# Layer-1 router folding and expert guess moved from the SSM channel loop into the first MoE layer

A Trainium2 kernel in raw Bass, reviewed for correctness before it was run.

## The reference

~~~python
import math
import jax, jax.numpy as jnp
from jax import lax
import numpy as np
D_MODEL = 1024
BATCH = 1
SEQ = 256
DEPTH = 2
N_A_LAYERS = DEPTH // 2
N_B_LAYERS = DEPTH - N_A_LAYERS
DN_ALPHA = (2 * DEPTH) ** 0.25
DN_BETA = (8 * DEPTH) ** -0.25
LN_EPS = 1e-5
SSM_EXPAND = 2
SSM_D_INNER = SSM_EXPAND * D_MODEL
SSM_HEAD_DIM = 64
SSM_HEADS = SSM_D_INNER // SSM_HEAD_DIM
SSM_GROUPS = 4
SSM_STATE = 128
SSM_CONV = 4
SSM_CHUNK = 128
SSM_CONV_DIM = SSM_D_INNER + 2 * SSM_GROUPS * SSM_STATE
SSM_IN_DIM = SSM_D_INNER + SSM_CONV_DIM + SSM_HEADS
ATTN_HEAD_DIM = 64
ATTN_GROUPS = ((128, 1, 6), (512, 4, 5), (2048, 16, 5))
ATTN_HEADS = sum(g[2] for g in ATTN_GROUPS)
ATTN_WIDTH = ATTN_HEADS * ATTN_HEAD_DIM
ATTN_BLOCK = 128
N_BUCKETS = 32
MAX_DISTANCE = 2048
MOE_GROUPS = 4
MOE_EXPERTS_PER_GROUP = 8
MOE_TOP_K = 2
MOE_D_FF = 512
kernel_name = 'yoco_ssd_dilated_attn_hmoe'
def layer_norm(x, g, b):
    xf = x.astype(jnp.float32)
    mu = jnp.mean(xf, -1, keepdims=True)
    var = jnp.mean(jnp.square(xf - mu), -1, keepdims=True)
    return ((xf - mu) * lax.rsqrt(var + LN_EPS) * g.astype(jnp.float32) + b.astype(jnp.float32)).astype(x.dtype)
def causal_depthwise_conv(u, w, b):
    k, c = w.shape
    out = lax.conv_general_dilated(u, w[:, None, :], window_strides=(1,), padding=[(k - 1, 0)],
                                   dimension_numbers=('NWC', 'WIO', 'NWC'), feature_group_count=c)
    return out + b
def ssd_chunked(x, dt, a, bm, cm):
    b, s, h, p = x.shape
    g, n = bm.shape[2], bm.shape[3]
    r = h // g
    c = s // SSM_CHUNK
    xc = (x * dt[..., None].astype(x.dtype)).reshape(b, c, SSM_CHUNK, g, r, p)
    adt = (dt * a).reshape(b, c, SSM_CHUNK, g, r).transpose(0, 1, 3, 4, 2)
    acs = jnp.cumsum(adt, axis=-1)
    bc = bm.reshape(b, c, SSM_CHUNK, g, n)
    cc = cm.reshape(b, c, SSM_CHUNK, g, n)
    tri = np.tril(np.ones((SSM_CHUNK, SSM_CHUNK), dtype=bool))
    decay_in = jnp.exp(jnp.where(tri, acs[..., :, None] - acs[..., None, :], -jnp.inf))
    cb = jnp.einsum('bcign,bcjgn->bcgij', cc, bc)
    y_diag = jnp.einsum('bcgrij,bcjgrp->bcigrp', cb[:, :, :, None] * decay_in, xc)
    decay_states = jnp.exp(acs[..., -1:] - acs)
    states = jnp.einsum('bcjgn,bcgrj,bcjgrp->bcgrpn', bc, decay_states, xc)
    chunk_decay = jnp.exp(acs[..., -1])
    def step(carry, inp):
        st, dec = inp
        return carry * dec[..., None, None] + st, carry
    _, prev = lax.scan(step, jnp.zeros_like(states[:, 0]),
                       (jnp.swapaxes(states, 0, 1), jnp.swapaxes(chunk_decay, 0, 1)))
    prev = jnp.swapaxes(prev, 0, 1)
    y_off = jnp.einsum('bcign,bcgrpn,bcgri->bcigrp', cc, prev, jnp.exp(acs))
    return (y_diag + y_off).reshape(b, s, h, p)
def mamba2_mixer(h, in_w, conv_w, conv_b, dt_bias, a_log, d_skip, norm_w, out_w):
    bsz, s, _ = h.shape
    gn = SSM_GROUPS * SSM_STATE
    zxbcdt = h @ in_w
    z = zxbcdt[..., :SSM_D_INNER]
    xbc = zxbcdt[..., SSM_D_INNER:SSM_D_INNER + SSM_CONV_DIM]
    dt_raw = zxbcdt[..., SSM_D_INNER + SSM_CONV_DIM:]
    xbc = jax.nn.silu(causal_depthwise_conv(xbc, conv_w, conv_b))
    xs = xbc[..., :SSM_D_INNER].reshape(bsz, s, SSM_HEADS, SSM_HEAD_DIM)
    bm = xbc[..., SSM_D_INNER:SSM_D_INNER + gn].reshape(bsz, s, SSM_GROUPS, SSM_STATE)
    cm = xbc[..., SSM_D_INNER + gn:].reshape(bsz, s, SSM_GROUPS, SSM_STATE)
    dt = jax.nn.softplus(dt_raw.astype(jnp.float32) + dt_bias.astype(jnp.float32))
    a = -jnp.exp(a_log.astype(jnp.float32))
    y = ssd_chunked(xs, dt, a, bm, cm) + d_skip[:, None] * xs
    y = y.reshape(bsz, s, SSM_D_INNER) * jax.nn.silu(z)
    yg = y.astype(jnp.float32).reshape(bsz, s, SSM_GROUPS, -1)
    yg = yg * lax.rsqrt(jnp.mean(jnp.square(yg), -1, keepdims=True) + LN_EPS)
    y = (yg.reshape(bsz, s, SSM_D_INNER) * norm_w).astype(h.dtype)
    return y @ out_w
def t5_bucket(dist):
    max_exact = N_BUCKETS // 2
    n = np.maximum(dist, 1).astype(np.float64)
    large = max_exact + (np.log(n / max_exact) / np.log(MAX_DISTANCE / max_exact)
                         * (N_BUCKETS - max_exact)).astype(np.int32)
    large = np.minimum(large, N_BUCKETS - 1)
    return np.where(dist < max_exact, dist, large).astype(np.int32)
def dilated_group(q, k, v, bias_tab, window, dil):
    bsz, s, hg, dh = q.shape
    w_sub = window // dil
    l = s // dil
    nb = -(-l // ATTN_BLOCK)
    lp = nb * ATTN_BLOCK
    def split(t):
        return t.reshape(bsz, l, dil, hg, dh)
    qb = jnp.pad(split(q), ((0, 0), (0, lp - l), (0, 0), (0, 0), (0, 0))).reshape(bsz, nb, ATTN_BLOCK, dil, hg, dh)
    def kblocks(t):
        tp = jnp.pad(split(t), ((0, 0), (ATTN_BLOCK, lp - l), (0, 0), (0, 0), (0, 0)))
        tp = tp.reshape(bsz, nb + 1, ATTN_BLOCK, dil, hg, dh)
        return jnp.concatenate([tp[:, :-1], tp[:, 1:]], axis=2)
    kb, vb = kblocks(k), kblocks(v)
    sc = jnp.einsum('bnqrhe,bnkrhe->bnrhqk', qb, kb).astype(jnp.float32) * (ATTN_HEAD_DIM ** -0.5)
    delta = (np.arange(ATTN_BLOCK)[:, None] + ATTN_BLOCK) - np.arange(2 * ATTN_BLOCK)[None, :]
    band = (delta >= 0) & (delta <= w_sub)
    kpos = np.arange(nb)[:, None] * ATTN_BLOCK + np.arange(2 * ATTN_BLOCK)[None, :] - ATTN_BLOCK
    valid = band[None] & (kpos >= 0)[:, None, :]
    bucket = t5_bucket(np.clip(delta, 0, None) * dil)
    bias = jnp.transpose(bias_tab.astype(jnp.float32)[bucket], (2, 0, 1))
    sc = jnp.where(valid[None, :, None, None], sc + bias[None, None, None], -jnp.inf)
    m = jnp.max(sc, -1, keepdims=True)
    pr = jnp.exp(sc - m)
    den = jnp.sum(pr, -1)
    o = jnp.einsum('bnrhqk,bnkrhe->bnqrhe', pr.astype(v.dtype), vb)
    o = o / jnp.transpose(den, (0, 1, 4, 2, 3))[..., None]
    lse = jnp.transpose(m[..., 0] + jnp.log(den), (0, 1, 4, 2, 3))
    o = o.reshape(bsz, lp, dil, hg, dh)[:, :l].reshape(bsz, s, hg, dh)
    lse = lse.reshape(bsz, lp, dil, hg)[:, :l].reshape(bsz, s, hg)
    return o, lse
def dilated_attention(h, q_w, k_sh, v_sh, o_w, rel_bias):
    bsz, s, _ = h.shape
    q = (h @ q_w).reshape(bsz, s, ATTN_HEADS, ATTN_HEAD_DIM)
    outs, lses = [], []
    h0 = 0
    for window, dil, nh in ATTN_GROUPS:
        o, lse = dilated_group(q[:, :, h0:h0 + nh], k_sh[:, :, h0:h0 + nh], v_sh[:, :, h0:h0 + nh],
                               rel_bias[:, h0:h0 + nh], window, dil)
        outs.append(o)
        lses.append(jnp.mean(lse, -1))
        h0 += nh
    n_g = len(ATTN_GROUPS)
    wts = jax.nn.softmax(jnp.stack(lses, -1), -1) * n_g
    o = jnp.concatenate([outs[g] * wts[..., g, None, None] for g in range(n_g)], axis=2)
    return o.reshape(bsz, s, ATTN_WIDTH).astype(h.dtype) @ o_w
def hier_moe(h, group_w, group_b, expert_w, expert_b, gate_w, up_w, down_w):
    bsz, s, d = h.shape
    t = h.reshape(-1, d)
    g_logits = (t @ group_w).astype(jnp.float32) + group_b
    g_prob = jax.nn.softmax(g_logits, -1)
    g_idx = jnp.argmax(g_logits, -1)
    g_val = jnp.take_along_axis(g_prob, g_idx[:, None], -1)
    e_logits = jnp.einsum('nd,gde->nge', t, expert_w).astype(jnp.float32) + expert_b
    e_sel = jnp.take_along_axis(e_logits, g_idx[:, None, None], axis=1)[:, 0]
    top_v, top_i = lax.top_k(e_sel, MOE_TOP_K)
    top_p = jax.nn.softmax(top_v, -1) * g_val
    e_gate = jnp.sum(jax.nn.one_hot(top_i, MOE_EXPERTS_PER_GROUP, dtype=jnp.float32) * top_p[..., None], axis=1)
    gates = jax.nn.one_hot(g_idx, MOE_GROUPS, dtype=jnp.float32)[:, :, None] * e_gate[:, None, :]
    out = jnp.zeros((t.shape[0], d), jnp.float32)
    for g in range(MOE_GROUPS):
        hid = jax.nn.silu(jnp.einsum('nd,edf->nef', t, gate_w[g])) * jnp.einsum('nd,edf->nef', t, up_w[g])
        out = out + jnp.einsum('nef,efd->nd', hid * gates[:, g, :, None].astype(hid.dtype), down_w[g])
    return out.reshape(bsz, s, d).astype(h.dtype)
def setup_inputs(seed: int = 0) -> dict:
    key = jax.random.key(seed)
    ks = jax.random.split(key, 24)
    def nrm(k, shape, scale):
        return jax.random.normal(k, shape, jnp.float32) * scale
    na, nbl, L = N_A_LAYERS, N_B_LAYERS, DEPTH
    G, E, F = MOE_GROUPS, MOE_EXPERTS_PER_GROUP, MOE_D_FF
    x = nrm(ks[0], (BATCH, SEQ, D_MODEL), 1.0)
    ssm_in_w = nrm(ks[1], (na, D_MODEL, SSM_IN_DIM), D_MODEL ** -0.5)
    ssm_conv_w = nrm(ks[2], (na, SSM_CONV, SSM_CONV_DIM), SSM_CONV ** -0.5)
    ssm_conv_b = nrm(ks[3], (na, SSM_CONV_DIM), 0.02)
    dt0 = jnp.exp(jax.random.uniform(ks[4], (na, SSM_HEADS), jnp.float32, math.log(1e-3), math.log(1e-1)))
    ssm_dt_bias = dt0 + jnp.log(-jnp.expm1(-dt0))
    ssm_a_log = jnp.log(jax.random.uniform(ks[5], (na, SSM_HEADS), jnp.float32, 1.0, 16.0))
    ssm_d = 1.0 + nrm(ks[6], (na, SSM_HEADS), 0.1)
    ssm_norm_w = 1.0 + nrm(ks[7], (na, SSM_D_INNER), 0.05)
    ssm_out_w = nrm(ks[8], (na, SSM_D_INNER, D_MODEL), SSM_D_INNER ** -0.5 * DN_BETA)
    kv_w = jnp.concatenate([nrm(ks[9], (D_MODEL, ATTN_WIDTH), D_MODEL ** -0.5),
                            nrm(ks[10], (D_MODEL, ATTN_WIDTH), D_MODEL ** -0.5 * DN_BETA)], axis=1)
    attn_q_w = nrm(ks[11], (nbl, D_MODEL, ATTN_WIDTH), D_MODEL ** -0.5)
    attn_o_w = nrm(ks[12], (nbl, ATTN_WIDTH, D_MODEL), ATTN_WIDTH ** -0.5 * DN_BETA)
    rel_bias = nrm(ks[13], (N_BUCKETS, ATTN_HEADS), 0.5)
    moe_group_w = nrm(ks[14], (L, D_MODEL, G), D_MODEL ** -0.5)
    moe_group_b = nrm(ks[15], (L, G), 0.01)
    moe_expert_w = nrm(ks[16], (L, G, D_MODEL, E), D_MODEL ** -0.5)
    moe_expert_b = nrm(ks[17], (L, G, E), 0.01)
    moe_gate_w = nrm(ks[18], (L, G, E, D_MODEL, F), D_MODEL ** -0.5)
    moe_up_w = nrm(ks[19], (L, G, E, D_MODEL, F), D_MODEL ** -0.5 * DN_BETA)
    moe_down_w = nrm(ks[20], (L, G, E, F, D_MODEL), F ** -0.5 * DN_BETA)
    ln_g = 1.0 + nrm(ks[21], (L, 2, D_MODEL), 0.05)
    ln_b = nrm(ks[22], (L, 2, D_MODEL), 0.02)
    return {'x': x, 'ssm_in_w': ssm_in_w, 'ssm_conv_w': ssm_conv_w, 'ssm_conv_b': ssm_conv_b,
            'ssm_dt_bias': ssm_dt_bias, 'ssm_a_log': ssm_a_log, 'ssm_d': ssm_d, 'ssm_norm_w': ssm_norm_w,
            'ssm_out_w': ssm_out_w, 'kv_w': kv_w, 'attn_q_w': attn_q_w, 'attn_o_w': attn_o_w,
            'rel_bias': rel_bias, 'moe_group_w': moe_group_w, 'moe_group_b': moe_group_b,
            'moe_expert_w': moe_expert_w, 'moe_expert_b': moe_expert_b, 'moe_gate_w': moe_gate_w,
            'moe_up_w': moe_up_w, 'moe_down_w': moe_down_w, 'ln_g': ln_g, 'ln_b': ln_b}
def reference(x, ssm_in_w, ssm_conv_w, ssm_conv_b, ssm_dt_bias, ssm_a_log, ssm_d, ssm_norm_w,
              ssm_out_w, kv_w, attn_q_w, attn_o_w, rel_bias, moe_group_w, moe_group_b,
              moe_expert_w, moe_expert_b, moe_gate_w, moe_up_w, moe_down_w, ln_g, ln_b):
    bsz, s, _ = x.shape
    h = x
    k_sh = v_sh = None
    for i in range(DEPTH):
        if i < N_A_LAYERS:
            mix = mamba2_mixer(h, ssm_in_w[i], ssm_conv_w[i], ssm_conv_b[i], ssm_dt_bias[i],
                               ssm_a_log[i], ssm_d[i], ssm_norm_w[i], ssm_out_w[i])
        else:
            if i == N_A_LAYERS:
                kv = (h @ kv_w).reshape(bsz, s, 2, ATTN_HEADS, ATTN_HEAD_DIM)
                k_sh, v_sh = kv[:, :, 0], kv[:, :, 1]
            j = i - N_A_LAYERS
            mix = dilated_attention(h, attn_q_w[j], k_sh, v_sh, attn_o_w[j], rel_bias)
        h = layer_norm(DN_ALPHA * h + mix, ln_g[i, 0], ln_b[i, 0])
        ffn = hier_moe(h, moe_group_w[i], moe_group_b[i], moe_expert_w[i], moe_expert_b[i],
                       moe_gate_w[i], moe_up_w[i], moe_down_w[i])
        h = layer_norm(DN_ALPHA * h + ffn, ln_g[i, 1], ln_b[i, 1])
    return h
_drawn_inputs = setup_inputs
def setup_inputs(seed=0):
    import zlib
    import numpy as np
    out = dict(_drawn_inputs(seed))
    spreads = {}
    factors = {'ssm_conv_b': 5.473, 'ssm_norm_w': 3.015, 'moe_group_b': 147.679, 'moe_expert_b': 37.006}
    for name, (base, spread) in spreads.items():
        noise = np.random.default_rng([zlib.crc32(name.encode()), seed]).standard_normal(out[name].shape)
        drawn = base * np.exp(spread * noise) if base else spread * noise
        out[name] = __import__('jax').numpy.asarray(drawn.astype(out[name].dtype))
    for name, factor in factors.items():
        out[name] = (out[name] * factor).astype(out[name].dtype)
    return out
~~~

## The kernel before

This version passed the check below.

Parts that the change does not touch are left out, as marked.

~~~python
import numpy as np
import concourse.bass as bass
from concourse import mybir
from contextlib import ExitStack
F32 = mybir.dt.float32
F32R = mybir.dt.float32r
ALU = mybir.AluOpType
ACT = mybir.ActivationFunctionType
AX = mybir.AxisListType
P = 128
D = 1024
S = 256
TB = S // P
KD = D // P
DI = 2048
NH = 32
HD = 64
G = 4
HG = NH // G
AH = 16
AGROUPS = ((0, 6), (6, 5), (11, 5))
E = 32
CAP = 64
NBLK = S // CAP
CAND = E * NBLK
NITEM = 44
assert CAND == P and NITEM >= E + (2 * S - E) // CAP + 5
RING = 6
SLOT = 4096
NSPLIT = 3
WARM = 15
ALPHA = 4.0 ** 0.25
EPS = 1e-5
SCALE = HD ** -0.5
J_IN = 0
J_Z = J_IN + 6
J_OUT = J_Z + 8
J_MOE0 = J_OUT + 8
J_ATT = J_MOE0
J_MOE1 = J_ATT + 16
C_CW, C_CB, C_NW = 0, 96, 120
C_ID, C_TRI, C_STRI, C_ONE, C_IOTA = 136, 264, 392, 520, 648
C_RW = C_IOTA + 64
RC = 40
C_DTW = C_RW + 2 * KD * RC
C_LNG = C_DTW + KD * NH
C_LNB = C_LNG + 4 * KD
C_EXP = C_LNB + 4 * KD
C_THR = C_EXP + 1
C_K = C_THR + 1
C_END = C_K + 1
R_DTB, R_AL, R_DS, R_RB = 0, 32, 64, 96
R_END = R_RB + 2 * RC
def program(nc, x, xT, consts, rows, in_w, out_w, kv_w, q_w, o_w, bias_pack, gate_w, up_w, down_w,
            ln_g, ln_b, out):
    ctx = ExitStack()
    with ctx:
        def sem(name):
            return ctx.enter_context(nc.semaphore(name))
        arena_words = 28400
        with nc.sbuf_tensor("split_ring", [P, RING, SLOT], F32R) as split_ring:
            pass
        ring = ctx.enter_context(nc.sbuf_tensor("ring", [P, RING, SLOT], F32))
        with nc.sbuf_tensor("split_arena", [P, arena_words], F32R) as split_arena:
            pass
        arena = ctx.enter_context(nc.sbuf_tensor("arena", [P, arena_words], F32))
        decay_rows = nc.dram_tensor("decay_rows", (NH, S), F32).ap()
        toeplitz_rows = nc.dram_tensor("toeplitz_rows", (AH, P // 4, 384), F32).ap()
        bank = [ctx.enter_context(nc.psum_tensor(f"bank{i}", [P, 512], F32)) for i in range(8)]
        top = [0]
        def take(n):
            v = arena[:, top[0]:top[0] + n]
            top[0] += n
            assert top[0] <= arena_words
            return v
        cst = take(C_END)
        row = take(R_END)
        h_at = top[0]
        h = take(TB * D).rearrange("p (t d) -> p t d", t=TB)
# ... lines 80 to 85 left out
        stri = cst[:, C_STRI:C_STRI + P]
        ones = cst[:, C_ONE:C_ONE + P]
        iota = cst[:, C_IOTA:C_IOTA + CAP]
        minus_half = take(TB)
# ... lines 90 to 92 left out
        prior = take(64)
        folded = take(2 * RC)
        work = top[0]
        xtok_f = take(TB * DI)
# ... lines 97 to 100 left out
        bcT = take(8 * S).rearrange("p (k s) -> p k s", k=8)
        cbm_flat = take(TB * G * P)
        cbm = cbm_flat.rearrange("p (g c i) -> p c g i", c=TB, g=G)
        dec_flat = take(2 * HG * P)
        btok = take(G * P).rearrange("p (g n) -> p g n", g=G)
# ... lines 106 to 110 left out
        xcm = take(2 * S).rearrange("p (b s) -> p b s", b=2)
        xdt = arena[:, conv_at:conv_at + 4 * S].rearrange("p (c x) -> p c x", c=TB)
        dts = take(10 * TB * NH).rearrange("p (a t h) -> p a t h", a=10, t=TB)
        sq = take(512)
# ... lines 115 to 147 left out
        y_low = split_arena[:, ylow_at:ylow_at + D]
        top[0] = arena_words - 4096
        bias = take(AH * S).rearrange("p (h c) -> p h c", h=AH)
        top[0] = work
# ... lines 152 to 157 left out
        take(KD * S)
        scb = take(2 * 384).rearrange("p (b c) -> p b c", b=2)
        pT = take(2 * 384).rearrange("p (b c) -> p b c", b=2)
        am = take(12 * 32).rearrange("p (a q h) -> p a q h", a=12, q=2)
        lnst2 = take(64)
        aT_high = split_arena[:, top[0]:top[0] + KD * S].rearrange("p (k s) -> p k s", k=KD)
        take(KD * S)
        aT_low = split_arena[:, hT_at:hT_at + KD * S].rearrange("p (k s) -> p k s", k=KD)
        oT_high = split_arena[:, oT_at:oT_at + KD * S].rearrange("p (k s) -> p k s", k=KD)
        oT_low = split_arena[:, kT_at:kT_at + KD * S].rearrange("p (k s) -> p k s", k=KD)
        assert top[0] <= arena_words - 4096 and moe_top <= arena_words - 4096
        small = ctx.enter_context(nc.sbuf_tensor("small", [P, 2, NITEM + 1], mybir.dt.int32))
        idx = ctx.enter_context(nc.sbuf_tensor("idx", [P, 32], mybir.dt.uint32))
        first = ctx.enter_context(nc.sbuf_tensor("first", [P, 2, 2], mybir.dt.int32))
        decays = [arena[:, hT_at:hT_at + KD * S], dec_flat]
        def dec_view(g):
            return decays[g % 2].rearrange("p (r c i) -> p r c i", r=HG, c=TB)
        acs_rows = sq[0:NH, 0:S]
        shifted = cbm_flat[:, 0:KD * RC].rearrange("p (k c) -> p k c", k=KD)
        bp = dec_flat[0:32, 0:384 * 2 + AH]
        trow = dec_flat[0:AH, 1024:1024 + 384]
        w_full = [sem(f"w_full{i}") for i in range(RING)]
        w_second = [sem(f"w_second{i}") for i in range(RING)]
        piece_low = sem("piece_low")
        w_used = sem("w_used")
        w_next = sem("w_next")
        x_in, c_in, r_in, h_in, b_in = (sem(n) for n in ("x_in", "c_in", "r_in", "h_in", "b_in"))
        ln_in = sem("ln_in")
        dve_c, act_c, pool_c = sem("dve_c"), sem("act_c"), sem("pool_c")
        dt_mm, dt_a, dt_b, dt_c, dt_dve, acs_mm, dt_ready = (sem(n) for n in (
            "dt_mm", "dt_a", "dt_b", "dt_c", "dt_dve", "acs_mm", "dt_ready"))
        x_split = sem("x_split")
        w_high, w_low_p, w_low_v = sem("w_high"), sem("w_low_p"), sem("w_low_v")
        ch_mm, ch_seed, ch_conv, ch_silu = sem("ch_mm"), sem("ch_seed"), sem("ch_conv"), sem("ch_silu")
        cb_mm, cb_ready, btok_mm, btok_ready = sem("cb_mm"), sem("cb_ready"), sem("btok_mm"), sem("btok_ready")
        xt_mm, xt_ready = sem("xt_mm"), sem("xt_ready")
        acs_row, acs_out = sem("acs_row"), sem("acs_out")
# ... lines 195 to 202 left out
        mix_mm = sem("mix_mm")
        fold_row, fold_mm = sem("fold_row"), sem("fold_mm")
        warm = sem("warm")
        h_ready = sem("h_ready")
# ... lines 207 to 321 left out
        CH = SLOT // 4
# ... lines 323 to 354 left out
        def _(pe):
# ... lines 356 to 403 left out
            pe.wait_ge(tb_row, 1)
            for t in range(TB):
                mm(bank[7][:, t * NH:(t + 1) * NH], tri, dts[:, 2, t, :], start=True, stop=True)
            mm(bank[7][:, 64:64 + NH], ones, dts[:, 2, 0, :], start=True, stop=True)
            for t in range(TB):
                last = mm(bank[7][0:NH, (t + 1) * P:(t + 2) * P], dts[:, 2, t, :], tri, start=True, stop=True)
            last.then_inc(acs_mm, 1)
            channel_tile(8)
            pe.wait_ge(ch_silu, 8)
            for c in range(TB):
                for g in range(G):
                    last = mm(bank[4 + c][:, g * P:(g + 1) * P], bcT[:, g, c * P:(c + 1) * P],
                              bcT[:, G + g, c * P:(c + 1) * P], start=True, stop=True)
            last.then_inc(cb_mm, 1)
            for g in range(G):
                last = nc.tensor.transpose(bank[6][:, g * P:(g + 1) * P], bcT[:, g, 0:P], ident)
            last.then_inc(btok_mm, 1)
            channel_tile(9)
            pe.wait_ge(fold_row, 2)
            mm(bank[3][:, 0:2 * RC], ones, folded[:, :], start=True, stop=True).then_inc(fold_mm, 1)
            for i in range(10, 24):
                if i == 11:
                    pe.wait_ge(cb_ready, 1)
                    xs_transpose(0)
                if i > 10:
                    xs_transpose(i - 10)
                channel_tile(i)
            def y_transposes(g, first_bank):
                pe.wait_ge(y_ready, g + 1)
                for i in range(4 * g, 4 * g + 4):
                    for t in range(TB):
                        c = (i % 2) * S + t * P
                        last = nc.tensor.transpose(bank[first_bank + (i % 4) // 2][:, c:c + P],
                                                   y[:, g, t, (i % 4) * P:(i % 4 + 1) * P], ident)
                last.then_inc(yT_mm, 1)
            def z_tile(g, t):
                j = J_Z + 2 * g
                if g:
# ... lines 442 to 509 left out
            def router_logits(L, t):
                first_bank = t_bank(2 * L) + 2 * t
                for half in range(2):
# ... lines 513 to 516 left out
                    for k in range(4 * half, 4 * half + 4):
                        c = C_RW + (L * KD + k) * RC
                        last = mm(bank[logit_bank(L)][:, t * RC:(t + 1) * RC], hT[:, k, t * P:(t + 1) * P], cst[:, c:c + RC],
                                  start=k == 0, stop=k == KD - 1)
                last.then_inc(moe[L]["logit"], 1)
# ... lines 522 to 580 left out
            def expert_pair(L, base, q, before, following, halves=False):
# ... lines 582 to 586 left out
                for t in range(TB):
                    last = mm(bank[7][:, S:S + 1], selg[:, t, :], ones[:, 0:1], start=t == 0, stop=t == TB - 1)
                last.then_inc(m["slot_turned"], 1)
                if following:
# ... lines 591 to 627 left out
            def experts(L, base, before):
# ... lines 629 to 634 left out
                mm(b[:, E:2 * E], stri, mask[:, 1, :], start=True, stop=False)
                mm(b[:, E:2 * E], ones, mask[:, 0, :], start=False, stop=True)
                for i in range(NBLK):
                    for t in range(TB):
                        last = mm(b[i * E:(i + 1) * E, 2 * E:2 * E + 1], mask[:, t, :], ones[:, 0:1],
                                  start=t == 0, stop=t == TB - 1)
                last.then_inc(m["rank"], 1)
# ... lines 642 to 654 left out
                def lists(k):
                    if k == 2:
                        pe.wait_ge(m["item"], L + 1)
                        mm(bank[5][0:1, 64:64 + NITEM], cst[:, C_EXP:C_EXP + 1], is_item, start=True, stop=True)
                        mm(bank[5][0:1, 128:128 + NITEM], ones[:, 0:1], is_item, start=True,
                           stop=True).then_inc(m["listed"], 1)
                    if k == 4:
                        pe.wait_ge(m["turnedc"], L + 1)
                        for i in range(2 * TB):
                            last = mm(bank[7][:, i * NITEM:(i + 1) * NITEM], tablesT[:, i * P:(i + 1) * P], is_item,
                                      start=True, stop=True)
                        last.then_inc(m["ranked"], 1)
                gate(L, base, 0, before, between=lists)
                up(L, base, 0, before)
                pe.wait_ge(m["route"], L + 1)
                further = further_pairs(pe, L)
                expert_pair(L, base, 0, before, True, True)
                with pe.Fori(1, further) as q:
                    expert_pair(L, base, q, before, True)
                expert_pair(L, base, further, before, False)
                return further + 1
            turn_normed(0, 1)
            router_logits(0, 1)
            pairs0 = experts(0, J_MOE0, None)
            keep_clock(8, 2)
            normed()
            def project(u):
                kind, n, j, first, last_use = UNITS[u]
                used_up = UNITS[u - 1][4] if u else False
                if u >= 2:
                    pe.wait_ge(att["ev_a"] if u % 2 == 0 else att["ev_v"], (u - 2) // 2 + 1)
                w_high_, w_low_ = high_low(j, KD)
                for n3, (w, a) in enumerate(((w_high_, aT_high), (w_low_, aT_high), (w_high_, aT_low))):
                    if u == 0 and n3 == 2:
                        pe.wait_ge(aT_rest, 4)
                    for k in range(KD):
                        if first and n3 == 0 and k % 2 == 0:
                            pe.wait_ge(piece_low, 28 + 2 * (j - J_ATT) + k // 2 + 1)
                        if u == 0 and n3 == 0 and k % 2 == 0:
                            pe.wait_ge(hT_v if k // 2 % 2 else hT_a, (1 if k // 2 % 2 else 3) + k // 4 + 1)
                        ends = dict(start=n3 == 0 and k == 0, stop=n3 == 2 and k == KD - 1)
                        if kind == "V":
                            last = mm(bank[u % 2][:, :], a[:, k, (n % 2) * P:(n % 2 + 1) * P], w[:, k, :], **ends)
# ... lines 698 to 772 left out
        def _(pool):
            T = nc.gpsimd.tensor_tensor
# ... lines 775 to 777 left out
            for i in range(1, 24):
# ... lines 779 to 782 left out
                if i == 8:
                    pool.wait_ge(tb_row, 1)
                    pool.dma_start(toeplitz_rows, trow.unsqueeze(1).to_broadcast([AH, P // 4, 384])).then_inc(tb_out, 16)
            def state_inputs(g):
                heads = slice(g * HG, (g + 1) * HG)
# ... lines 788 to 793 left out
                T(xw.rearrange("p (r c) -> p r c", r=HG), xtok[:, g, 0, :].rearrange("p (r c) -> p r c", r=HG),
                  dts[:, 7, 0, heads].unsqueeze(2).to_broadcast([P, HG, HD]), ALU.mult).then_inc(xw_ready, 1)
            state_inputs(0)
            for g in range(G):
                if g:
                    pool.wait_ge(y_gated, g)
                for t in range(TB):
                    T(xd[:, t, :].rearrange("p (r c) -> p r c", r=HG),
                      xtok[:, g, t, :].rearrange("p (r c) -> p r c", r=HG),
                      row[:, R_DS + g * HG:R_DS + (g + 1) * HG].unsqueeze(2).to_broadcast([P, HG, HD]),
                      ALU.mult).then_inc(xd_ready, 1)
                for c in range(4):
# ... lines 806 to 858 left out
        def _(act):
            A = nc.scalar.activation
            link = in_order(act, act_c)
            act.dma_start(row[:, :], rows.partition_broadcast(P)).then_inc(r_in, 16)
            act.dma_start(bp[:, :], bias_pack).then_inc(b_in, 16)
            def load_ln(n):
# ... lines 865 to 901 left out
            def dt_steps():
                act.wait_ge(dt_a, 1)
                A(dts[:, 1, :, :], dts[:, 1, :, :], ACT.Exp).then_inc(dt_b, 1)
                act.wait_ge(r_in, 16)
                A(dts[:, 9, 0, :], row[:, R_AL:R_AL + NH], ACT.Exp).then_inc(dt_b, 1)
                act.wait_ge(dt_b, 2)
                A(dts[:, 1, :, :], dts[:, 1, :, :], ACT.Ln, bias=1.0).then_inc(dt_b, 1)
# ... lines 909 to 1109 left out
        def _(dve):
            V = nc.vector
# ... lines 1112 to 1114 left out
            def dt_steps():
                dve.wait_ge(dt_mm, 1)
                dve.wait_ge(r_in, 16)
                link(V.tensor_tensor(dts[:, 0, :, :], bank[6][:, 0:64].rearrange("p (t h) -> p t h", t=TB),
                                     row[:, R_DTB:R_DTB + NH].unsqueeze(1).to_broadcast([P, TB, NH]), ALU.add))
                link(V.tensor_scalar(dts[:, 2, :, :], dts[:, 0, :, :], -1.0, None, ALU.mult))
                V.tensor_tensor(dts[:, 1, :, :], dts[:, 0, :, :], dts[:, 2, :, :], ALU.min).then_inc(dt_a, 1)
                link(V.tensor_scalar(dts[:, 8, :, :], dts[:, 0, :, :], 0.0, None, ALU.max))
            def dt_end():
                dve.wait_ge(dt_b, 3)
                link(V.tensor_tensor(dts[:, 8, :, :], dts[:, 8, :, :], dts[:, 1, :, :], ALU.add))
                V.scalar_tensor_tensor(dts[:, 2, :, :], dts[:, 8, :, :], -1.0,
                                       dts[:, 9, 0:1, :].to_broadcast([P, TB, NH]), ALU.mult,
                                       ALU.mult).then_inc(dt_ready, 1)
                dve.wait_ge(tb_mm, 1)
                V.tensor_tensor(trow[:, :], bank[7][0:AH, 0:384], bp[0:AH, 384:768], ALU.add).then_inc(tb_row, 1)
            def fold_router(L):
                w = cst[:, C_RW + L * KD * RC:C_RW + (L + 1) * KD * RC].rearrange("p (k c) -> p k c", k=KD)
                gain = cst[:, C_LNG + 2 * L * KD:C_LNG + (2 * L + 1) * KD]
                shift = cst[:, C_LNB + 2 * L * KD:C_LNB + (2 * L + 1) * KD]
                link(times(shifted, w, shift.unsqueeze(2).to_broadcast([P, KD, RC])))
                link(V.tensor_reduce(folded[:, L * RC:(L + 1) * RC], shifted.rearrange("p k c -> p c k"), AX.X, ALU.add))
                times(w, w, gain.unsqueeze(2).to_broadcast([P, KD, RC])).then_inc(fold_row, 1)
            def likely_experts(L):
                c = R_RB + L * RC
                score, best = prior[:, 0:E], prior[:, E:E + 8]
                at, same = prior[:, 40:48], prior[:, 48:56]
                link(V.scalar_tensor_tensor(score.rearrange("p (g e) -> p g e", g=G),
                                            row[:, c:c + G].unsqueeze(2).to_broadcast([P, G, 8]), 16.0,
                                            row[:, c + 8:c + RC].rearrange("p (g e) -> p g e", g=G),
                                            ALU.mult, ALU.add))
                link(V.max(best, score))
                link(V.max_index(idx[:, 16:24], best, score))
                link(V.tensor_copy(at, idx[:, 16:24]))
                link(V.tensor_tensor(same[:, 0:1], at[:, 0:1], at[:, 1:2], ALU.is_equal))
                link(V.tensor_tensor(at[:, 1:2], at[:, 1:2], same[:, 0:1], ALU.add))
                link(V.tensor_scalar(same[:, 1:2], at[:, 1:2], E - 0.5, -1.0 * E, ALU.is_gt, ALU.mult))
                link(V.tensor_tensor(at[:, 1:2], at[:, 1:2], same[:, 1:2], ALU.add))
                link(V.tensor_tensor(same[:, 2:4], at[:, 0:2], cst[:, C_K:C_K + 1].to_broadcast([P, 2]),
                                     ALU.is_equal))
                link(V.scalar_tensor_tensor(first_at[:, L:L + 1], same[:, 3:4], 2.0, same[:, 2:3], ALU.mult, ALU.add))
                link(V.scalar_tensor_tensor(threshold[:, L:L + 1], first_at[:, L:L + 1], 1.0e6,
                                            cst[:, C_THR:C_THR + 1], ALU.mult, ALU.add))
                V.tensor_copy(first[:, L, :], at[:, 0:2]).then_inc(moe[L]["first"], 1)
            def times(out, a, b):
                return V.scalar_tensor_tensor(out, a, 1.0, b, ALU.mult, ALU.mult)
            def decay_weights(g):
                for c in range(TB):
                    times(xdt[:, c, :].rearrange("p (r x) -> p r x", r=HG),
                          xtok[:, g, c, :].rearrange("p (r x) -> p r x", r=HG),
                          dts[:, 8, c, g * HG:(g + 1) * HG].unsqueeze(2).to_broadcast([P, HG, HD]))
                dve.wait_ge(dec_exp, g + 1)
                by_head = decays[g % 2].rearrange("p (r s) -> p r s", r=HG)
                times(by_head, by_head, cbm_flat[:, g * S:(g + 1) * S].unsqueeze(1).to_broadcast([P, HG, S])
                      ).then_inc(dec_ready, 1)
            V.memset(xtok_f[:, 0:P + 512], 0.0).then_inc(warm, 1)
            dve.wait_ge(x_split, 1)
            V.tensor_tensor(xT_low, hT[:, :, :], xT_high, ALU.subtract).then_inc(x_split, 1)
            split_low(dve, V, 1, w_low_v)
            for i in range(24):
                if i == 2:
                    dve.wait_ge(c_in, 16)
                    dve.wait_ge(r_in, 16)
                    likely_experts(0)
                    fold_router(0)
                if i == 3:
                    dt_steps()
                if i == 5:
                    dt_end()
                if i == 7:
                    fold_router(1)
                if i == 12:
                    dve.wait_ge(fold_mm, 1)
                    V.tensor_tensor(folded[:, :], bank[3][:, 0:2 * RC], row[:, R_RB:R_RB + 2 * RC], ALU.add)
                if i == 14:
                    likely_experts(1)
                if i == 9:
                    dve.wait_ge(cb_mm, 1)
                    for c in range(TB):
                        ins = V.tensor_tensor(cbm[:, c, :, :], bank[4 + c][:, :].rearrange("p (g i) -> p g i", g=G),
                                              tri.unsqueeze(1).to_broadcast([P, G, P]), ALU.mult)
                    ins.then_inc(cb_ready, 1)
                dve.wait_ge(ch_seed, i + 1)
                for s in (1, 2, 3):
                    ins = V.scalar_tensor_tensor(conv_acc[:, i % 2, s:S], bank[i % 2][:, 0:S - s],
                                                 cw(chan[i], 3 - s), conv_acc[:, i % 2, s:S], ALU.mult, ALU.add)
                    if s < 3:
                        link(ins)
                    else:
                        ins.then_inc(ch_conv, 1)
                if i % 3 == 1 and i + 3 < 24:
                    split_low(dve, V, i + 3, w_low_v)
                if i == 8:
                    dve.wait_ge(acs_mm, 1)
# ... lines 1209 to 1224 left out
            for g in range(G):
# ... lines 1226 to 1231 left out
                dve.wait_ge(yo_mm, g + 1)
                ea = dts[:, 5, 1, g * HG:(g + 1) * HG].unsqueeze(2).to_broadcast([P, HG, HD])
                link(V.tensor_tensor(xd[:, 1, :].rearrange("p (r c) -> p r c", r=HG),
                                     bank[yo_bank(g)][:, :].rearrange("p (r c) -> p r c", r=HG), ea, ALU.mult))
                link(V.scalar_tensor_tensor(y[:, g, 1, :], y[:, g, 1, :], 1.0, xd[:, 1, :], ALU.mult, ALU.add))
                dve.wait_ge(z_ready, g + 1)
                times(y[:, g, :, :], y[:, g, :, :], zs[:, g % 2, :, :]).then_inc(y_gated, 1)
                if g + 1 < G:
                    decay_weights(g + 1)
# ... lines 1241 to 1244 left out
                for t in range(TB):
                    ins = V.scalar_tensor_tensor(y[:, g, t, :], y[:, g, t, :], st[:, t:t + 1],
                                                 ones[:, 0:1].to_broadcast([P, 512]), ALU.mult, ALU.mult)
                ins.then_inc(y_ready, 1)
            yT_split(3, 0)
# ... lines 1250 to 1302 left out
            def slots(n):
                return iota.unsqueeze(1).unsqueeze(1).to_broadcast([P, TB, n, CAP])
            def of_pair(table, q):
                return table[:, :, bass.ds(q * 2, 2)].unsqueeze(3).to_broadcast([P, TB, 2, CAP])
            def select(m, r):
                V.tensor_tensor(sel.rearrange("p t (e c) -> p t e c", e=2), slots(2), r,
# ... lines 1309 to 1359 left out
            def experts(L, base, before):
                m = moe[L]
                T = V.tensor_tensor
# ... lines 1363 to 1365 left out
                dd = rt[:, 72:74].rearrange("p (t e) -> p t e", t=TB)
                lg = r3(80, RC, 0)
                gtop = r3(160, 8, 0)
                goh = r3(176, 4, 0)
# ... lines 1370 to 1383 left out
                dve.wait_ge(m["logit"], TB * L + 2)
                link(T(lg, bank[logit_bank(L)][:, 0:2 * RC].rearrange("p (t e) -> p t e", t=TB),
                       folded[:, L * RC:(L + 1) * RC].unsqueeze(1).to_broadcast([P, TB, RC]), ALU.add))
                ix = idx[:, 0:16].rearrange("p (t e) -> p t e", t=TB)
                for t in range(TB):
# ... lines 1389 to 1391 left out
                link(V.tensor_scalar(fi, ix, 1.0, None, ALU.add))
                link(T(goh, iota[:, 0:4].unsqueeze(1).to_broadcast([P, TB, 4]),
                       fi[:, :, 0:1].to_broadcast([P, TB, 4]), ALU.is_equal))
                link(T(tmp, lg[:, :, 8:RC].rearrange("p t (g e) -> p t g e", g=G),
                       goh.unsqueeze(3).to_broadcast([P, TB, G, 8]), ALU.mult))
                link(V.tensor_reduce(sl, tmp.rearrange("p t g e -> p t e g"), AX.X, ALU.add))
                for t in range(TB):
                    link(V.max(etop[:, t, :], sl[:, t, :]))
                    link(V.max_index(ix[:, t, :], etop[:, t, :], sl[:, t, :]))
                T(dd, etop[:, :, 1:2], etop[:, :, 0:1], ALU.subtract).then_inc(m["dsub"], 1)
                link(V.tensor_scalar(fi, ix, 1.0, None, ALU.add))
                i8 = iota[:, 0:8].unsqueeze(1).to_broadcast([P, TB, 8])
                link(T(oh0, i8, fi[:, :, 0:1].to_broadcast([P, TB, 8]), ALU.is_equal))
                link(T(oh1, i8, fi[:, :, 1:2].to_broadcast([P, TB, 8]), ALU.is_equal))
                link(T(sl, oh0, oh1, ALU.add))
                T(mask.rearrange("p t (g e) -> p t g e", g=G), goh.unsqueeze(3).to_broadcast([P, TB, G, 8]),
                  sl.unsqueeze(2).to_broadcast([P, TB, G, 8]), ALU.mult).then_inc(m["mask"], 1)
                dve.wait_ge(m["rank"], L + 1)
                link(T(gt, bank[4][:, 0:2 * E].rearrange("p (t e) -> p t e", t=TB), mask, ALU.mult))
                link(T(gt, gt, mask, ALU.add))
                for i, e in enumerate(guess):
                    ins = T(sel[:, :, i * CAP:(i + 1) * CAP], iota.unsqueeze(1).to_broadcast([P, TB, CAP]),
                            gt[:, :, bass.ds(e, 1)].to_broadcast([P, TB, CAP]), ALU.is_equal)
                ins.then_inc(m["sel"], 1)
# ... lines 1416 to 1419 left out
                dve.wait_ge(m["gexp"], L + 1)
                link(V.tensor_reduce(gval, ge, AX.X, ALU.add))
                dve.wait_ge(m["dexp"], L + 1)
                link(V.tensor_scalar(rr, dd, 1.0, None, ALU.add))
# ... lines 1424 to 1429 left out
                for b in range(NBLK):
                    ins = T(tables[:, 1, :, b * E:(b + 1) * E].rearrange("p t (g e) -> p t g e", g=G),
                            goh.unsqueeze(3).to_broadcast([P, TB, G, 8]),
                            oh0.unsqueeze(2).to_broadcast([P, TB, G, 8]), ALU.mult)
                ins.then_inc(m["table"], 1)
                dve.wait_ge(m["place"], L + 1)
                link(V.scalar_tensor_tensor(cnt[:, 0:1], bank[5][:, 0:1], 3.0, active, ALU.add, ALU.mult))
                link(T(cnt[:, 1:2], cnt[:, 0:1], first_at[:, L:L + 1], ALU.add))
                T(is_item, iota[:, 0:NITEM], cnt[:, 1:2].to_broadcast([P, NITEM]), ALU.is_equal).then_inc(m["item"], 1)
                copy_exT(m, 1)
                dve.wait_ge(m["listed"], L + 1)
                link(V.tensor_copy(small[0:1, L, 0:NITEM], bank[5][0:1, 64:64 + NITEM]))
                taken = bank[5][0:1, 130:128 + NITEM].rearrange("p (i two) -> p i two", two=2)
                link(V.tensor_reduce(cnt[0:1, 5:6], taken[:, :, 0], AX.X, ALU.add))
                link(V.tensor_copy(small[0:1, L, NITEM:NITEM + 1], cnt[0:1, 5:6]))
                V.tensor_copy(cnt[:, 6:7], cnt[:, 0:1]).then_inc(m["route"], 1)
                n = TB * NITEM
                dve.wait_ge(m["ranked"], L + 1)
                link(V.tensor_copy(rank_item.rearrange("p t i -> p (t i)"), bank[7][:, 0:n]))
                link(V.tensor_copy(gate_item.rearrange("p t i -> p (t i)"), bank[7][:, n:2 * n]))
                dve.wait_ge(m["route"], L + 1)
                further = further_pairs(dve, L)
                select_slots(m, 0)
                select(m, of_pair(rank_item, 1))
                with dve.Fori(0, further) as q:
                    expert_pair(m, base, q, before, True)
                expert_pair(m, base, further, before, False)
                return further + 1
            dve.wait_ge(h_in, 16)
            mix_norm(0, lambda t, c: bank[4 + 2 * t + c][:, :], lnst)
            copy_turned(0)
            pairs0 = experts(0, J_MOE0, None)
            dve.wait_ge(h_ready, 1)
            for t in range(TB):
                normalise(1, yacc, lnst, t)
            copy_hT()
            def projected(u):
                dve.wait_ge(att["proj"], u + 1)
                V.tensor_copy(unit_buffer(u), bank[u % 2][:, 0:512 if UNITS[u][0] == "V" else S]
                              ).then_inc(att["ev_v"], 1)
            def logits(n):
                dve.wait_ge(att["score"], n + 1)
                if n >= 2:
                    dve.wait_ge(att["pt"], n - 1)
                s = scb[:, n % 2, :]
                V.scalar_tensor_tensor(s[:, 0:P], bank[4 + n % 2][:, 0:P], SCALE, bias[:, n, P:S],
                                       ALU.mult, ALU.add)
                link(V.scalar_tensor_tensor(s[:, P:384], bank[4 + n % 2][:, P:384], SCALE, bias[:, n, :],
                                            ALU.mult, ALU.add))
                V.tensor_reduce(am[:, 0, 0, n:n + 1], s[:, 0:P], AX.X, ALU.max)
                link(V.tensor_reduce(am[:, 0, 1, n:n + 1], s[:, P:384], AX.X, ALU.max))
                V.tensor_scalar(am[:, 1, :, n:n + 1], am[:, 0, :, n:n + 1], -1.0, None,
                                ALU.mult).then_inc(att["negmax"], 1)
            for i, (a, n) in enumerate(AGROUPS):
                V.memset(am[:, 9, :, i:i + 1], 1.0 / n)
            dve.wait_ge(tb_in, 64)
            for kind, n in ATT_ORDER:
                if kind == "project" and n % 2 == 1:
                    projected(n)
                elif kind == "scores":
                    logits(n)
            for i, (a, n) in enumerate(AGROUPS):
                link(V.tensor_reduce(am[:, 5, :, i:i + 1], am[:, 0, :, a:a + n], AX.X, ALU.add))
            link(V.tensor_tensor(am[:, 5, :, 0:3], am[:, 5, :, 0:3], am[:, 9, :, 0:3], ALU.mult))
            link(V.tensor_reduce(am[:, 7, :, 0:1], am[:, 5, :, 0:3], AX.X, ALU.max))
            V.tensor_tensor(am[:, 6, :, 0:3], am[:, 5, :, 0:3], am[:, 7, :, 0:1].to_broadcast([P, TB, 3]),
                            ALU.subtract).then_inc(att["lse"], 1)
            def product(out, a, b):
                return V.tensor_tensor(out, a, b, ALU.mult)
            den, part, root = am[:, 2, :, :], am[:, 10, :, :], am[:, 3, :, :]
            dve.wait_ge(att["prob"], AH - 1)
            product(part[:, :, 0:3], den[:, :, 0:3], den[:, :, 3:6])
            product(part[:, :, 6:8], den[:, :, 6:8], den[:, :, 8:10])
            link(product(part[:, :, 11:13], den[:, :, 11:13], den[:, :, 13:15]))
            product(part[:, :, 0:1], part[:, :, 0:1], part[:, :, 1:2])
            product(part[:, :, 6:7], part[:, :, 6:7], part[:, :, 7:8])
            link(product(part[:, :, 11:12], part[:, :, 11:12], part[:, :, 12:13]))
            product(root[:, :, 0:1], part[:, :, 0:1], part[:, :, 2:3])
            product(root[:, :, 1:2], part[:, :, 6:7], den[:, :, 10:11])
            dve.wait_ge(att["prob"], AH)
            product(root[:, :, 2:3], part[:, :, 11:12], den[:, :, 15:16]).then_inc(att["den"], 1)
            link(V.reciprocal(am[:, 8, :, :], den))
            dve.wait_ge(att["wexp"], 1)
            dve.wait_ge(att["root"], 1)
            link(product(am[:, 6, :, 0:3], am[:, 6, :, 0:3], root[:, :, 0:3]))
            link(V.tensor_reduce(am[:, 7, :, 1:2], am[:, 6, :, 0:3], AX.X, ALU.add))
            link(V.reciprocal(am[:, 7, :, 2:3], am[:, 7, :, 1:2]))
            link(V.scalar_tensor_tensor(am[:, 6, :, 0:3], am[:, 6, :, 0:3], 3.0,
                                        am[:, 7, :, 2:3].to_broadcast([P, TB, 3]), ALU.mult, ALU.mult))
            for i, (a, n) in enumerate(AGROUPS):
                ins = product(am[:, 8, :, a:a + n], am[:, 8, :, a:a + n], am[:, 6, :, i:i + 1].to_broadcast([P, TB, n]))
            link(ins)
            dve.wait_ge(att["oc"], 4)
            for i in range(2):
                o4 = osb[:, :, i * 512:(i + 1) * 512].rearrange("p t (r c) -> p t r c", r=AH // 2)
                product(o4, o4, am[:, 8, :, 8 * i:8 * i + 8].unsqueeze(3).to_broadcast([P, TB, AH // 2, HD])
                        ).then_inc(att["o"], 1)
            for i in range(4):
# ... lines 1528 to 1542 left out
COMBINE = ((0, 0, 7), (1, 0, 4), (0, 1, 0), (1, 1, 1))
UNITS = [("K", i, J_ATT, i == 0, i == 3) for i in range(4)]
# ... lines 1545 to 1548 left out
CHUNKS_AFTER = {0: 1, 1: 1, 2: 1, 3: 1, 5: 1, 6: 1, 7: 1, 8: 1, 9: 2, 10: 2, 11: 3, 12: 1, 14: 1, 15: 1, 16: 1, 17: 1}
assert sum(CHUNKS_AFTER.values()) == 5 * 4
UNIT_OF_HEADS = [4 + i if i < 4 else 13 + 2 * (i - 4) for i in range(8)]
UNIT_OF_V = [9, 11]
# ... lines 1553 to 1568 left out
ATT_ORDER = attention_order()
# ... lines 1570 to 1579 left out
def kernel(**inputs):
# ... lines 1581 to 1599 left out
    consts = np.concatenate([
# ... lines 1601 to 1603 left out
        np.eye(P, dtype=f), (k[:, None] <= k[None]).astype(f), (k[:, None] < k[None]).astype(f),
        np.ones((P, P), f), np.broadcast_to(np.arange(1, CAP + 1, dtype=f), (P, CAP)),
        lay(router[0]), lay(router[1]), lay(a["ssm_in_w"][0][:, 5120:5152]),
        a["ln_g"].reshape(4 * KD, P).T, a["ln_b"].reshape(4 * KD, P).T,
# ... lines 1608 to 1625 left out
    args = [nc.dram_tensor("in_" + n, v.shape, F32, kind="ExternalInput").ap() for n, v in arrays.items()]
    args.append(nc.dram_tensor("out_0", (1, S, D), F32, kind="ExternalOutput").ap())
# ... lines 1628 to 1631 left out
~~~

## The change

The Vector engine's work during the convolution tiles is shortened by taking out what only the second layer's router needs. The gain/shift fold of the layer-1 router weights and the guess of its likely experts now run inside the first MoE layer, after the routing and before the pair loop. The cross-partition sum of the fold becomes one 40-column matmul per layer, the second issued after the first MoE layer. Its bias is added just before the attention scores, and the layer-1 product gets its own scratch at the top of the arena.

~~~diff
--- before.py
+++ after.py
@@ -172,9 +172,10 @@
         decays = [arena[:, hT_at:hT_at + KD * S], dec_flat]
         def dec_view(g):
             return decays[g % 2].rearrange("p (r c i) -> p r c i", r=HG, c=TB)
         acs_rows = sq[0:NH, 0:S]
-        shifted = cbm_flat[:, 0:KD * RC].rearrange("p (k c) -> p k c", k=KD)
+        shifted = [a.rearrange("p (k c) -> p k c", k=KD)
+                   for a in (cbm_flat[:, 0:KD * RC], arena[:, arena_words - 1600:arena_words - 1600 + KD * RC])]
         bp = dec_flat[0:32, 0:384 * 2 + AH]
         trow = dec_flat[0:AH, 1024:1024 + 384]
         w_full = [sem(f"w_full{i}") for i in range(RING)]
         w_second = [sem(f"w_second{i}") for i in range(RING)]
@@ -418,10 +419,12 @@
             for g in range(G):
                 last = nc.tensor.transpose(bank[6][:, g * P:(g + 1) * P], bcT[:, g, 0:P], ident)
             last.then_inc(btok_mm, 1)
             channel_tile(9)
-            pe.wait_ge(fold_row, 2)
-            mm(bank[3][:, 0:2 * RC], ones, folded[:, :], start=True, stop=True).then_inc(fold_mm, 1)
+            def fold_sum(L):
+                pe.wait_ge(fold_row, L + 1)
+                mm(bank[3][:, 0:RC], ones, folded[:, L * RC:(L + 1) * RC], start=True, stop=True).then_inc(fold_mm, 1)
+            fold_sum(0)
             for i in range(10, 24):
                 if i == 11:
                     pe.wait_ge(cb_ready, 1)
                     xs_transpose(0)
@@ -675,8 +678,9 @@
                 return further + 1
             turn_normed(0, 1)
             router_logits(0, 1)
             pairs0 = experts(0, J_MOE0, None)
+            fold_sum(1)
             keep_clock(8, 2)
             normed()
             def project(u):
                 kind, n, j, first, last_use = UNITS[u]
@@ -1131,11 +1135,16 @@
             def fold_router(L):
                 w = cst[:, C_RW + L * KD * RC:C_RW + (L + 1) * KD * RC].rearrange("p (k c) -> p k c", k=KD)
                 gain = cst[:, C_LNG + 2 * L * KD:C_LNG + (2 * L + 1) * KD]
                 shift = cst[:, C_LNB + 2 * L * KD:C_LNB + (2 * L + 1) * KD]
-                link(times(shifted, w, shift.unsqueeze(2).to_broadcast([P, KD, RC])))
-                link(V.tensor_reduce(folded[:, L * RC:(L + 1) * RC], shifted.rearrange("p k c -> p c k"), AX.X, ALU.add))
+                product = shifted[L]
+                link(times(product, w, shift.unsqueeze(2).to_broadcast([P, KD, RC])))
+                link(V.tensor_reduce(folded[:, L * RC:(L + 1) * RC], product.rearrange("p k c -> p c k"), AX.X, ALU.add))
                 times(w, w, gain.unsqueeze(2).to_broadcast([P, KD, RC])).then_inc(fold_row, 1)
+            def fold_bias(L):
+                dve.wait_ge(fold_mm, L + 1)
+                V.tensor_tensor(folded[:, L * RC:(L + 1) * RC], bank[3][:, 0:RC],
+                                row[:, R_RB + L * RC:R_RB + (L + 1) * RC], ALU.add)
             def likely_experts(L):
                 c = R_RB + L * RC
                 score, best = prior[:, 0:E], prior[:, E:E + 8]
                 at, same = prior[:, 40:48], prior[:, 48:56]
@@ -1180,15 +1189,10 @@
                 if i == 3:
                     dt_steps()
                 if i == 5:
                     dt_end()
-                if i == 7:
-                    fold_router(1)
                 if i == 12:
-                    dve.wait_ge(fold_mm, 1)
-                    V.tensor_tensor(folded[:, :], bank[3][:, 0:2 * RC], row[:, R_RB:R_RB + 2 * RC], ALU.add)
-                if i == 14:
-                    likely_experts(1)
+                    fold_bias(0)
                 if i == 9:
                     dve.wait_ge(cb_mm, 1)
                     for c in range(TB):
                         ins = V.tensor_tensor(cbm[:, c, :, :], bank[4 + c][:, :].rearrange("p (g i) -> p g i", g=G),
@@ -1450,8 +1454,11 @@
                 dve.wait_ge(m["route"], L + 1)
                 further = further_pairs(dve, L)
                 select_slots(m, 0)
                 select(m, of_pair(rank_item, 1))
+                if L == 0:
+                    fold_router(1)
+                    likely_experts(1)
                 with dve.Fori(0, further) as q:
                     expert_pair(m, base, q, before, True)
                 expert_pair(m, base, further, before, False)
                 return further + 1
@@ -1481,8 +1488,9 @@
                 V.tensor_scalar(am[:, 1, :, n:n + 1], am[:, 0, :, n:n + 1], -1.0, None,
                                 ALU.mult).then_inc(att["negmax"], 1)
             for i, (a, n) in enumerate(AGROUPS):
                 V.memset(am[:, 9, :, i:i + 1], 1.0 / n)
+            fold_bias(1)
             dve.wait_ge(tb_in, 64)
             for kind, n in ATT_ORDER:
                 if kind == "project" and n % 2 == 1:
                     projected(n)
~~~

## The check

The check is the build for the chip, then a run in the instruction-level simulator with its race detector on. The run must end, and the outputs must be finite and agree with the reference within bounds. The ways it can end:

A. it passes
B. a data race: two accesses to the same memory (SBUF, PSUM or DRAM) that nothing orders, a PSUM bank conflict among them
C. a semaphore race: a wait that different increments can meet, or an increment or clear that is not ordered with a wait and can change what the wait sees
D. deadlock or hang: instructions wait on each other for ever, whether the build finds the cycle, the simulator stops, or the run times out
E. NaN or inf turns up in an output or on the way
F. wrong values: finite, but they differ from the reference by more than the check allows
G. a read of memory that was never written or still holds another tile's data, or an access out of bounds
H. the build refuses the kernel: no space, an operand or instruction that the hardware rules do not allow, or a check of the builder such as low-precision accumulation
I. the chip stops the program with an error

## The review, before the run

**Scratch for the fold, `shifted[1]`.** This is the riskiest place. It occupies `arena_words - 1600` up to `arena_words - 1600 + KD * RC`, which is words 26800 to 27120. `bias = take(AH * S)` starts at `arena_words - 4096` = 24304 and ends at 28400. The scratch therefore lies wholly inside `bias`, at offsets 2496 to 2816, which is the end of head 9 and all of head 10.

`bias` is filled by DMAs counted in `tb_in`. The Vector engine waits for them only at `dve.wait_ge(tb_in, 64)`, in the attention phase. `fold_router(1)` writes and reduces the scratch long before that, after `select(m, of_pair(rank_item, 1))` in `experts(0)`, and waits for no DMA.

The change adds no wait on the issuing side either. It is safe only if the bias load is already issued after something that follows the fold, such as the last expert pair.

The assertion `moe_top <= arena_words - 4096` keeps MoE buffers out of `bias`. That suggests the load runs while MoE buffers are live. If the load is issued once the SSM buffers are dead, it is unordered with both the write in `times(product, w, ...)` and the read in the reduce. The issue site is in lines not shown, so this stays open.

**Bank 3.**
- `fold_sum(0)` writes 40 columns where 80 were written, at the same point, and `fold_bias(0)` reads at the same `i == 12`. The earlier wait value is covered by `channel_tile(9)`, which already follows the Vector engine closely.
- `fold_sum(1)` writes bank 3 after `experts(0)`. `COMBINE` ends in banks 7, 4, 0 and 1, so the last undrained readers are probably elsewhere.
- `normed()` then transposes eight 256-column blocks, which is four banks. `fold_bias(1)` reads only after `copy_hT()`. If those four start at bank 0, bank 3 is overwritten first and the layer-1 router bias becomes wrong values. If they start at bank 4, the sum survives. `project` uses banks 0 and 1, which makes 4 likelier.
- A later attention write to bank 3 probably depends on `negmax`, which the Vector engine raises after `fold_bias(1)`.

**Semaphore counts.**
- `fold_row` goes to 1 at `i == 2` and to 2 in `experts(0)`. The waits are `L + 1`.
- `fold_mm` goes to 1 and then 2 from `fold_sum`, and the waits are 1 and 2.
- `first` still gets one increment per layer, in layer order. `likely_experts(1)` now comes later, but before the first MoE's pair loop. Nothing on the path to it visibly needs the second increment.
- No cycle shows. `fold_router(1)` waits for nothing but its own links, and PE reaches `fold_sum(1)` only after pairs that the Vector engine serves after the fold.

**Other storage.**
- `folded[:, 40:80]` is written by the linked reduce, read by PE after `fold_row` reaches 2, and overwritten only after `fold_mm` reaches 2. `experts(0)` reads only columns 0 to 40.
- The layer-1 weights in `cst` are scaled in place before `fold_row` reaches 2. PE waits for that before it can reach `router_logits(1)`.
- `prior` and `idx[:, 16:24]` are private to the guess, while the routing uses `idx[:, 0:16]`. `first`, `first_at` and `threshold` are indexed by layer.
- `product` in `fold_router` is a local name and does not collide with the later function.
- `shifted[0]` in `cbm_flat` is finished before `cbm` is written at `i == 9`.

**Shapes and numerics.** Both views are `[P, 8, 40]`. The sum is the same fp32 matmul against `ones`, split by layer, and each part gets its own slice of `R_RB`. Nothing is read before it is written.

The place that deserves the least trust is the layer-1 scratch inside `bias`, which no visible line orders against the bias DMAs. The bank 3 result held across `normed()` comes second.

A 0.36, B 0.43, C 0.02, D 0.04, E 0.01, F 0.11, G 0.01, H 0.01, I 0.01

Forecast: B

## The result

The version failed with a data race.

~~~text
RaceCondition: Single-core race (core 0)
WRITE(arena) without proper synchronization with prior op WRITE(arena) that updates tb_in to 16, but this WRITE only waited on tb_in >= 0. The prior op is SDMA packets on SWDGE queue 0 (qPoolDynamic) engines 0,1,2,3,4,5,6,7,8,9,10,11,12,13,14,15 (#1 on engine 0).
Prior Instruction I-4014 :  PL DMACopy wait:S[y_ready]>=4 out=[dt.float32@arena_set+24304:[[113600, 32], [256, 16], [1, 256]]] in=[dt.float32@toeplitz_rows_set+127:[[380, 32], [12288, 16], [1, 256]]] queue=qPoolDynamic mode=Copy oob_is_err=True cce_op=AluOpType.bypass single_packet=False ant_dge_precooked=False  update:S[tb_in]+=16
Current Instruction I-5522 : DVE TensorScalarPtr out=[dt.float32@arena_set+26800:[[28400, 128], [1, 320]]] in=[dt.float32@arena_set+1032:[[28400, 128], [1, 320]], 1, dt.float32@arena_set+1656:[[28400, 128], [1, 8], [0, 40]]] op0=AluOpType.mult reverse0=False op1=AluOpType.mult reverse1=False apply_transpose=False is_tensor_scalar_addr=False is_scalar_tensor_tensor=True is_tensor_tensor_scan=False negate_second_output=False  update:S[dve_c]++1
~~~

## The repair

A later version passed the same check. Against the failing version:

~~~diff
--- before.py
+++ after.py
@@ -168,19 +168,19 @@
         assert top[0] <= arena_words - 4096 and moe_top <= arena_words - 4096
         small = ctx.enter_context(nc.sbuf_tensor("small", [P, 2, NITEM + 1], mybir.dt.int32))
         idx = ctx.enter_context(nc.sbuf_tensor("idx", [P, 32], mybir.dt.uint32))
         first = ctx.enter_context(nc.sbuf_tensor("first", [P, 2, 2], mybir.dt.int32))
         decays = [arena[:, hT_at:hT_at + KD * S], dec_flat]
         def dec_view(g):
             return decays[g % 2].rearrange("p (r c i) -> p r c i", r=HG, c=TB)
         acs_rows = sq[0:NH, 0:S]
         shifted = [a.rearrange("p (k c) -> p k c", k=KD)
-                   for a in (cbm_flat[:, 0:KD * RC], arena[:, arena_words - 1600:arena_words - 1600 + KD * RC])]
+                   for a in (cbm_flat[:, 0:KD * RC], cbm_flat[:, KD * RC:2 * KD * RC])]
         bp = dec_flat[0:32, 0:384 * 2 + AH]
         trow = dec_flat[0:AH, 1024:1024 + 384]
         w_full = [sem(f"w_full{i}") for i in range(RING)]
         w_second = [sem(f"w_second{i}") for i in range(RING)]
         piece_low = sem("piece_low")
         w_used = sem("w_used")
         w_next = sem("w_next")
         x_in, c_in, r_in, h_in, b_in = (sem(n) for n in ("x_in", "c_in", "r_in", "h_in", "b_in"))
         ln_in = sem("ln_in")
~~~

## Why

**The fault.** The change gave the layer-1 fold its own scratch:

`arena[:, arena_words - 1600:arena_words - 1600 + KD * RC]`

With `arena_words = 28400`, `KD = 8` and `RC = 40`, that is words 26800 to 27120 of every partition. These words were already owned. `top[0] = arena_words - 4096` followed by `bias = take(AH * S)` puts the attention bias table at words 24304 to 28400. The scratch covers offsets 2496 to 2816 of it, which is the last 64 columns of head 9 and all 256 of head 10.

**The two writes.** The tool's operands identify both instructions.

- The prior write is the Pool queue's DMA from `toeplitz_rows` to `arena_set+24304`, 16 runs of 256 words on 32 partitions. Its partition step is 113600 = 4 × 28400, so it fills every fourth partition. It is the DMA that takes `tb_in` to 16. The Vector engine's later wait is for 64, which fits four such DMAs.
- The current write goes to `arena_set+26800`, 320 words on 128 partitions. Its inputs start at words 1032 and 1656. `C_RW` is 712, so layer 1's router weights start at 712 + 320 = 1032. `C_LNB` is 1640, so layer 1's shift starts at 1640 + 16 = 1656. The instruction is therefore `link(times(product, w, ...))` in `fold_router(1)`.

**The order of events.** The DMA waits for `y_ready` to reach 4. The Vector engine raises that value with `ins.then_inc(y_ready, 1)` for the last SSM group, before the first MoE layer. The load may start from then on. The Vector engine goes on to `experts(0, J_MOE0, None)` and runs `fold_router(1)` before the pair loop. Its only shown wait on the load is `dve.wait_ge(tb_in, 64)`, in the attention phase. At the fold it has seen `tb_in >= 0`, as the message says, so nothing orders the two writes.

Before the change no such clash existed. `fold_router(1)` ran at channel tile 7, in `cbm_flat`, well before the load could start.

**The repair.** Its one changed line moves the layer-1 scratch to `cbm_flat[:, KD * RC:2 * KD * RC]`, words 320 to 640 of a 1024-word buffer. Apart from the fold's own reduces, the shown readers of that buffer are in `decay_weights`, on the Vector engine itself, and they come before `experts(0)` in its program. The scratch is no longer cut out of `bias`, and the run with the race detector on passed, so the repair cures the fault.

A wait for `tb_in >= 64` before the fold would order the writes but leave router products in `bias`, which `logits(9)` and `logits(10)` read (not run). That order would not save the table.

The rest of the change survives untouched in the passing version: `fold_sum`, `fold_bias`, the new call sites and the counts of `fold_row` and `fold_mm`. Their bank 3 use and semaphore counts are therefore not the cause.

**What is not settled.** The tool's report shows one race and no outputs, so it does not show which write would land last or what the outputs would have been. The MoE layout and the Pool lines that issue the load are left out above. That `cbm_flat` is free during the first MoE layer rests on the shown readers and on the passing run.

## On a chip

Yes: if the load lands first, the fold leaves router products in the bias of heads 9 and 10, and if it lands between the fold's write and its reduce, the layer-1 fold sums attention bias on the partitions the load has reached. If it lands after the reduce, neither value is lost. This rests on the code and on the Trainium skill's page "DMA: Bandwidth & Descriptors", which gives a DMA's completion semaphore as the ordering a kernel author has. No chip run is shown.

## The review in hindsight

The review was right, and the deciding step was arithmetic: it placed the scratch at words 26800 to 27120, "wholly inside `bias`", and then looked for a wait before the fold and found only `dve.wait_ge(tb_in, 64)` in the attention phase. The tool reports exactly that pair of writes.

Its guess about the load was also right. It read the assertion on `moe_top` as a sign that the load runs while MoE buffers are live, and named a load issued once the SSM buffers are dead as the case in which the accesses are unordered. The message gives the wait as `y_ready` reaching 4. The issue site is in lines left out above, so leaving that point open was fair.

Its second worry, bank 3 being overwritten before `fold_bias(1)`, did not come true. The passing version keeps those lines.

One thing it could have added is that a wait before the fold would not help: a fold that waits for the load still destroys the table. It said the placement is safe only if the load comes after the fold, which implies this without spelling it out.

## What to carry to other kernels

When a step moves to a later phase and gets scratch at a raw offset, turn the offset into word numbers and compare them with every view that aliases the region, including those taken after the allocator's top was reset. A buffer not yet read may already be the target of a prefetch, so look for the wait that starts its DMA and not only for the wait before its first reader. Where the buffer holds data still to be read, move the scratch, as the repair did, and check its new place in the same way; making the scratch write wait for the load would order the writes and still lose the data.
